# A change to a kernel

A Trainium2 kernel in Tile. Each change is traced through the code before it is run; then its result is given, and at the end why.

## The inputs

From the reference program:

~~~python
D_MODEL = 1024
BATCH = 1
SEQ = 512
DEPTH = 2
DEC_BATCH = 8
DEC_SEQ = 4
PAST_LEN = 4096
PAGE_SIZE = 128
N_MIXERS = 2
POOL_WINDOWS = (2, 4, 8, 16)
POOL_GROUPS = len(POOL_WINDOWS)
POOL_GROUP_DIM = D_MODEL // POOL_GROUPS
POOL_CTX = max(POOL_WINDOWS) - 1
N_HEADS = 8
HEAD_K = 128
HEAD_V = D_MODEL // N_HEADS
F_DIM = N_HEADS * HEAD_K
V_DIM = N_HEADS * HEAD_V
GLA_CHUNK = 64
D_FF = 2816
CONV_W = 3
N_POOL = (DEPTH + 1) // 2
N_HGRN = DEPTH // 2
EPS = 1e-6
kernel_name = "hybrid_pool_hgrn2_convffn_step"
_drawn_inputs = setup_inputs
def setup_inputs(seed: int = 0) -> dict:
    key = jax.random.key(seed)
    ks = jax.random.split(key, 24)
    f32 = jnp.float32
    nrm = lambda k, shape, s: jax.random.normal(k, shape, f32) * s
    return {
        "x_prompt": nrm(ks[0], (BATCH, SEQ, D_MODEL), 1.0),
        "x_sample": nrm(ks[1], (DEC_BATCH, DEC_SEQ, D_MODEL), 1.0),
        "state_pool": nrm(ks[2], (N_POOL, DEC_BATCH, POOL_CTX, D_MODEL), 1.0),
        "state_hgrn": nrm(ks[3], (N_HGRN, DEC_BATCH, N_HEADS, HEAD_K, HEAD_V), 0.5),
        "state_ffn_conv": nrm(ks[4], (DEPTH, DEC_BATCH, CONV_W - 1, 2 * D_FF), 1.0),
        "norm_mix_pre": 1.0 + nrm(ks[5], (DEPTH, D_MODEL), 0.05),
        "norm_mix_post": 1.0 + nrm(ks[6], (DEPTH, D_MODEL), 0.05),
        "norm_ffn_pre": 1.0 + nrm(ks[7], (DEPTH, D_MODEL), 0.05),
        "norm_ffn_post": 1.0 + nrm(ks[8], (DEPTH, D_MODEL), 0.05),
        "pool_w": nrm(ks[9], (N_POOL, POOL_GROUPS, POOL_GROUP_DIM, POOL_GROUP_DIM), POOL_GROUP_DIM ** -0.5),
        "pool_scale": 1.0 + nrm(ks[10], (N_POOL, D_MODEL), 0.1),
        "hgrn_w_in": nrm(ks[11], (N_HGRN, D_MODEL, 2 * F_DIM + 2 * V_DIM), D_MODEL ** -0.5),
        "hgrn_lb_logits": nrm(ks[12], (DEPTH, F_DIM), 0.5),
        "hgrn_gnorm": 1.0 + nrm(ks[13], (N_HGRN, HEAD_V), 0.05),
        "hgrn_w_out": nrm(ks[14], (N_HGRN, V_DIM, D_MODEL), V_DIM ** -0.5),
        "ffn_w_up": nrm(ks[15], (DEPTH, D_MODEL, 2 * D_FF), D_MODEL ** -0.5),
        "ffn_conv_w": nrm(ks[16], (DEPTH, CONV_W, 2 * D_FF), 0.5),
        "ffn_conv_b": nrm(ks[17], (DEPTH, 2 * D_FF), 0.02),
        "ffn_w_down": nrm(ks[18], (DEPTH, D_FF, D_MODEL), D_FF ** -0.5),
    }
def setup_inputs(seed=0):
    import zlib
    import numpy as np
    out = dict(_drawn_inputs(seed))
    spreads = {}
    factors = {}
    for name, (base, spread) in spreads.items():
        noise = np.random.default_rng([zlib.crc32(name.encode()), seed]).standard_normal(out[name].shape)
        drawn = base * np.exp(spread * noise) if base else spread * noise
        out[name] = __import__('jax').numpy.asarray(drawn.astype(out[name].dtype))
    for name, factor in factors.items():
        out[name] = (out[name] * factor).astype(out[name].dtype)
    return out
~~~

## The kernel

This version passes the check below. Parts that the changes do not touch are left out, as marked.

~~~python
from contextlib import ExitStack
import numpy as np
import concourse.bacc as _bacc
import concourse.bass as bass
import concourse.tile as _tile
from concourse import mybir as _mybir
from concourse._compat import with_exitstack
from concourse.bass_utils import run_bass_kernel_spmd
F32 = _mybir.dt.float32
F32R = _mybir.dt.float32r
I32 = _mybir.dt.int32
AF = _mybir.ActivationFunctionType
ALU = _mybir.AluOpType
P = 128
D = 1024
KT = 8
SEQ = 512
NB = 8
NL = 4
NS = NB * NL
TOK = SEQ + NS
HP = SEQ // 2
HS = NS // 2
HT = HP + HS
WIN = (2, 4, 8, 16)
CTX = 15
FF = 2816
NPAIR = FF // P
NH = 8
EPS = 1e-6
PARTS = (8, 7, 7)
LEVELS = (1, 2, 4, 8, 16, 32, 64)
BANDW = tuple(P + w - 1 for w in WIN)
BOFF = tuple(sum(BANDW[:i]) for i in range(4))
BTOT = sum(BANDW)
UW = 2 + SEQ + NB * 6
GRP_D = 4
GRP_U = 6
RS_SEED, RS_S = 1595561600.0, 0.99995631
RS_A, RS_C = -3.180956322605204, 2.9610539841936094
RS_B, RS_D = -0.6773422020261817, 0.9603053427686068
O_MPRE, O_MPOST, O_FPRE, O_FPOST = 0, 16, 32, 48
O_PSC, O_LB, O_GN = 64, 72, 88
O_CW, O_CB = 89, 89 + 264
NPAR = O_CB + 88
C_ID, C_ONE, C_SB, C_MASK, C_BM = 0, 128, 256, 256 + 192, 256 + 192 + 448
NCST = C_BM + NB
class Plan:
    def __init__(self, tc):
        self.tc, self.ops, self.acc, self.tiles, self.tags = tc, [], {}, {}, {}
    def engine(self, name, eng):
        plan = self
        class Engine:
            def __getattr__(self, op):
                return lambda *a, **k: plan.record(name, getattr(eng, op), op, a, k)
        return Engine()
    @staticmethod
    def area(ap):
        if not hasattr(ap, "tensor"):
            ap = ap[tuple(slice(None) for _ in ap.shape)]
        t, (ps, pn), free = ap.tensor, ap.ap[0], ap.ap[1:]
        lo = ap.offset % ps
        hi = lo + sum((n - 1) * st for st, n in free) + 1
        return t, ap.offset // ps, ap.offset // ps + pn, lo, hi
    def hold(self, ap):
        t, p0, p1, lo, hi = self.area(ap)
        w = max(h[0] for h in self.acc[t.name] if h[1] and h[5] < hi and lo < h[6])
        self.held = set(self.ops[w][5])
    held = set()
    def record(self, eng, fn, name, args, kw):
        i = len(self.ops)
        outs = [args[0]] + [kw[k] for k in ("accum_out",) if k in kw]
        ins = [a for a in list(args[1:]) + [v for k, v in kw.items() if k != "accum_out"] if hasattr(a, "shape")]
        preds, slots, firsts = self.held, [], set()
        self.held = set()
        for w, ap in [(False, a) for a in ins] + [(True, a) for a in outs]:
            if not hasattr(ap, "tensor") and not hasattr(ap, "tag"):
                continue
            if str(getattr(ap, "space", "")).endswith(bass.MemoryType.DRAM):
                continue
            t, p0, p1, lo, hi = self.area(ap)
            psum = str(ap.space).endswith(bass.MemoryType.PSUM)
            key = t.name
            if key not in self.tiles:
                self.tiles[key] = [t.tag, []]
                bufs = t.bufs or t.tag_meta.bufs
                self.tags.setdefault(t.tag, [bufs, []])[1].append(key)
                slots.append(key)
            tl = self.tiles[key][1]
            if tl and tl[0] != i:
                firsts.add(tl[0])
            if not tl or tl[-1] != i:
                tl.append(i)
            hist = self.acc.setdefault(key, [])
            keep = []
            for h in hist:
                j, hw, he, q0, q1, l0, h0 = h
                over = q0 < p1 and p0 < q1 and l0 < hi and lo < h0
                bank = psum and he != eng and l0 // 512 <= (hi - 1) // 512 and lo // 512 <= (h0 - 1) // 512
                if j != i and ((over and (w or hw)) or bank):
                    preds.add(j)
                if not (w and j != i and p0 <= q0 and q1 <= p1 and lo <= l0 and h0 <= hi and not psum):
                    keep.append(h)
            keep.append((i, w, eng, p0, p1, lo, hi))
            self.acc[key] = keep[-400:] if psum else keep
        firsts -= preds
        preds |= firsts
        self.ops.append([eng, fn, name, args, kw, preds, slots, self.cost(eng, name, args, kw), firsts])
    @staticmethod
    def cost(eng, name, args, kw):
        out = args[0]
        n = 1
        for v in out.shape[1:]:
            n *= v
        if eng == "PE":
            f32 = str(args[1].dtype).endswith("float32")
            m = 1
            for v in args[1].shape[1:]:
                m *= v
            if name == "transpose":
                return 0.113
            return max(4 * n, 4 * min(m, 128)) / 2400 + 0.008 if f32 else n / 2400 + 0.003
        if name == "dma_start":
            return 0.475 if eng == "SP" else 1.0
        if eng == "ACT":
            return 0.1 + n / 1200 + (0.05 if "scale" in kw else 0)
        if eng == "DVE":
            return 0.065 + n / (1550 if name == "tensor_scalar" else 960) + (0.06 if name.startswith("scalar_t") else 0)
        return 0.05 + n / 400
    def emit(self):
        ops, inf = self.ops, float("inf")
        n = len(ops)
        lat = {}
        names = ("PE", "DVE", "ACT", "POOL", "SP")
        for a in names:
            for b in names:
                lat[a, b] = 0.0 if a == b == "PE" else 0.13 if a == b else 0.18
        extra = [[] for _ in range(n)]
        for bufs, keys in self.tags.values():
            for q in range(bufs, len(keys)):
                extra[self.tiles[keys[q]][1][0]] += self.tiles[keys[q - bufs]][1]
        dma = lambda o: 2.0 + int(np.prod(o[3][0].shape)) * 4 / 359e3
        dur = [o[7] + (dma(o) if o[2] == "dma_start" else 0) for o in ops]
        tail = [0.0] * n
        nextpe = None
        for i in range(n - 1, -1, -1):
            o = ops[i]
            tail[i] += dur[i]
            if o[0] == "PE":
                if nextpe is not None:
                    tail[i] = max(tail[i], dur[i] + tail[nextpe])
                nextpe = i
            for j in set(o[5]) | {e for e in extra[i] if e < i}:
                tail[j] = max(tail[j], tail[i] + lat[ops[j][0], o[0]])
        succ = [[] for _ in range(n)]
        miss = [0] * n
        for i, o in enumerate(ops):
            miss[i] = len(o[5])
            for j in o[5]:
                succ[j].append(i)
        free = {e: 0.0 for e in names}
        dma_free = 0.0
        est = [0.0] * n
        ready = {e: [i for i in range(n) if ops[i][0] == e and not miss[i]] for e in names}
        end = [0.0] * n
        left = {k: len(v[1]) for k, v in self.tiles.items()}
        head = {t: list(v[1]) for t, v in self.tags.items()}
        open_at = {t: [0.0] * v[0] for t, v in self.tags.items()}
        order = []
        def slot_time(i):
            at = 0.0
            need = {}
            for k in ops[i][6]:
                t = self.tiles[k][0]
                c = need.get(t, 0)
                keys = head[t]
                free_n = len(open_at[t])
                if free_n <= c:
                    return inf
                if keys[c] != k and not k.startswith("pr"):
                    ahead = keys[0:keys.index(k)]
                    if t.startswith("t_"):
                        if free_n < 7 or len(ahead) > 60:
                            return inf
                    elif free_n < c + 2 or sum(not a.startswith("pr") for a in ahead) > c:
                        return inf
                at = max(at, sorted(open_at[t])[c])
                need[t] = c + 1
            return at
        for _ in range(n):
            best = None
            for e in names:
                if not ready[e]:
                    continue
                cand = []
                lo = inf
                for i in ready[e]:
                    s = slot_time(i) if ops[i][6] else 0.0
                    if s == inf:
                        continue
                    a = max(est[i], s, free[e])
                    cand.append((a, i))
                    lo = min(lo, a)
                if lo == inf:
                    continue
                if best is None or lo < best[0]:
                    best = (lo, e, cand)
            if best is None:
                for e in names:
                    for i in ready[e]:
                        print("BLK", e, i, ops[i][2], [(k, head[self.tiles[k][0]][:3], len(open_at[self.tiles[k][0]])) for k in ops[i][6]])
            assert best is not None, "no slot"
            lo, e, cand = best
            i = max((c for c in cand if c[0] <= lo + 0.01), key=lambda c: (tail[c[1]], -c[1]))[1]
            at = max(c[0] for c in cand if c[1] == i)
            ready[e].remove(i)
            o = ops[i]
            for k in o[6]:
                t = self.tiles[k][0]
                open_at[t].remove(min(open_at[t]))
                head[t].remove(k)
            free[e] = at + o[7]
            if o[2] == "dma_start":
                st = max(at + o[7] + 0.65, dma_free)
                dma_free = st + dma(o) - 2.0
                end[i] = dma_free + 1.0
            else:
                end[i] = free[e]
            order.append((at, i))
            for j in succ[i]:
                miss[j] -= 1
                est[j] = max(est[j], end[i] + lat[e, ops[j][0]])
                if not miss[j]:
                    ready[ops[j][0]].append(j)
            for k in {x for x in self.uses(i)}:
                left[k] -= 1
                if not left[k]:
                    last = max(end[x] for x in self.tiles[k][1])
                    open_at[self.tiles[k][0]].append(last + 0.1)
        self.order = order
        self.tail, self.end = tail, end
        last, made = {}, {}
        self.made = made
        dep = _mybir.DependencyInfo(_mybir.DependencyClass.NoSync, _mybir.DependencyReason.DATA)
        nc = self.tc.nc
        with self.tc.manual_schedule(engines={e.engine for e in (nc.tensor, nc.vector, nc.scalar, nc.gpsimd, nc.sync)}):
            for _, i in sorted(order):
                o = ops[i]
                r = made[i] = o[1](*o[3], **o[4])
    def uses(self, i):
        if not hasattr(self, "use"):
            self.use = {}
            for k, (_, l) in self.tiles.items():
                for x in l:
                    self.use.setdefault(x, []).append(k)
        return self.use.get(i, [])
@with_exitstack
def trunk_step(ctx: ExitStack, tc: _tile.TileContext, xT, xp, xs, spool, s0, fctx, par, gb0, cst, bands,
               pw, wup, wdn, win, wout, yT, o_pp, o_ps, o_hp, o_hs, o_ff):
    nc = tc.nc
    plan = Plan(tc)
    PE, DVE, ACT, POOL, SP = (plan.engine(*e) for e in (
        ("PE", nc.tensor), ("DVE", nc.vector), ("ACT", nc.scalar), ("POOL", nc.gpsimd), ("SP", nc.sync)))
    one = ctx.enter_context(tc.tile_pool(name="one", bufs=1))
    big = ctx.enter_context(tc.tile_pool(name="big", bufs=1))
    tp = ctx.enter_context(tc.tile_pool(name="tp", bufs=24))
    wp = ctx.enter_context(tc.tile_pool(name="wp", bufs=3))
    rp = ctx.enter_context(tc.tile_pool(name="rp", bufs=2))
    sm = ctx.enter_context(tc.tile_pool(name="sm", bufs=4))
    psp = ctx.enter_context(tc.tile_pool(name="psp", bufs=2, space=bass.MemoryType.PSUM))
    pap = ctx.enter_context(tc.tile_pool(name="pap", bufs=4, space=bass.MemoryType.PSUM))
    def tt(shape=(P, TOK), dt=F32):
        return tp.tile(list(shape), dt, tag="t", name="t")
    def kslot(dt, shape=(P, 2, HT)):
        return tp.tile(list(shape), dt, tag="k", name="k", bufs=KT)
    def ps2():
        return psp.tile([P, 2, 512], F32, tag="ps", name="ps")
    def ps1():
        return pap.tile([P, 512], F32, tag="pa", name="pa")
    stream = []
    for gidx in range(4):
        stream.append((pw[gidx], 4))
    up_i, dn_i = {}, {}
    def add_ffn(li):
        p0 = 0
        for pi, n in enumerate(PARTS):
            for j in range(p0, p0 + n):
                up_i[li, j] = len(stream)
                stream.append((wup[li, j], KT))
                up_i[li, NPAIR + j] = len(stream)
                stream.append((wup[li, NPAIR + j], KT))
            for o in range(KT):
                dn_i[li, pi, o] = len(stream)
                stream.append((wdn[pi][li, o], n))
            p0 += n
    hin_i, hout_i = {}, {}
# ... lines 297 to 300 left out
    for h in range(NH):
        hgrn_order.append(("g", h))
    for kind, h in hgrn_order:
        hin_i[kind, h] = len(stream)
        stream.append((win["qfig".index(kind) * NH + h], KT))
    for o in range(KT):
        hout_i[o] = len(stream)
        stream.append((wout[o], KT))
    add_ffn(1)
    prepared = {}
    special = {}
    nxt = [0]
    def ensure(upto):
        while nxt[0] <= min(upto, len(stream) - 1):
# ... lines 315 to 317 left out
            raw = wp.tile([P, KT * P], F32, tag="raw", name="raw")
            SP.dma_start(raw[:, 0:kc * P], src)
            chunks = []
            for c0 in range(0, kc, 4):
                n = min(4, kc - c0) * P
                if i in special:
                    sp, q = special[i]
                    wh, wl = sp[q + len(chunks)], sp[q + 2 + len(chunks)]
                else:
                    wh = wp.tile([P, 4 * P], F32R, tag="wh", name="wh", bufs=10)
                    wl = wp.tile([P, 4 * P], F32R, tag="wl", name="wl", bufs=10)
                r = raw[:, c0 * P:c0 * P + n]
                ACT.activation(wh[:, 0:n], r, AF.Identity)
                DVE.tensor_tensor(wl[:, 0:n], r, wh[:, 0:n].bitcast(F32), op=ALU.subtract)
                chunks.append((wh, wl))
            prepared[i] = chunks
    def spare_slot(blocks, tag=None):
        if tag is None:
            sp = [kslot(F32R, (P, 4 * P)) for _ in range(8)]
        else:
            t = big.tile([P, 8, 4 * P], F32R, tag=tag, name="sp")
            sp = [t[:, q, :] for q in range(8)]
        for q, i in enumerate(blocks):
            special[i] = (sp, 4 * q)
    LOOK = 3
    def wsl(i, k):
        wh, wl = prepared[i][k // 4]
        s = slice((k % 4) * P, (k % 4 + 1) * P)
        return wh[:, s], wl[:, s]
    def mm3(o, i, k, rH, rL, hf, first, last):
        wh, wl = wsl(i, k)
        PE.matmul(o, wh, rH(k, hf), start=first, stop=False)
        PE.matmul(o, wh, rL(k, hf), start=False, stop=False)
        PE.matmul(o, wl, rH(k, hf), start=False, stop=last)
    def block(i, rH, rL, kc, tick=None):
        t = ps2()
        for k in range(kc):
            for hf in range(2):
                mm3(t[:, hf, 0:HT], i, k, rH, rL, hf, k == 0, k == kc - 1)
                if tick:
                    tick()
        return t
    def group(idx, rH, rL, kc, each, hook=None, hold=(0, 0), pair=0, wide=()):
        for hf in range(2):
            held = []
            os_ = {}
            step = 0
            runs = [range(pair)] if pair and hf == 0 else []
            runs += [[g] for g in range(pair if runs else 0, len(idx))]
            for run in runs:
                for g in run:
                    if hf == 0 and g in wide:
                        if g == wide[0] or wide.index(g) % 2 == 0:
                            two = ps2()
                        os_[g] = two[:, wide.index(g) % 2, 0:HT]
                    else:
                        os_[g] = ps1()[:, 0:HT]
                for k in range(kc):
                    for g in run:
                        mm3(os_[g], idx[g], k, rH, rL, hf, k == 0, k == kc - 1)
                        for act in (hook or {}).get((hf, step), ()):
                            act()
                        step += 1
                for g in run:
                    held.append((g, os_[g]))
                if run[-1] >= hold[hf]:
                    for a in held:
                        each(a[0], a[1], hf)
                    held = []
    prm = one.tile([P, NPAR], F32, name="prm")
    cs = one.tile([P, NCST], F32, name="cs")
    wz = tt((P, 256))
    hx = [tt((P, 512)) for _ in range(2)]
    hy = [tt((P, 512)) for _ in range(2)]
    gb = [tt((P, 512)) for _ in range(2)]
    htok = [[kslot(F32, (P, 512)) for _ in range(2)] for _ in range(4)]
    bf = tt((P, BTOT))
    br = tt((P, BTOT))
    DVE.memset(wz, 0.0)
    for q in range(2):
        DVE.memset(hx[q][32:64, :], 0.0)
        DVE.memset(hx[q][64:P, :], 0.0)
    def load_tok(j):
        for q in range(2):
            SP.dma_start(htok[j][q], xp[j * P:(j + 1) * P, q * 512:(q + 1) * 512])
    load_tok(0)
    SP.dma_start(bf, bands[0])
    load_tok(1)
    for q in range(2):
        for s in range(2):
            POOL.dma_start(hx[q][64 + 32 * s:80 + 32 * s, :], xs[s * 16:(s + 1) * 16, q * 512:(q + 1) * 512])
        POOL.dma_start(gb[q][64:128, :], gb0[:, q * 512:(q + 1) * 512])
    SP.dma_start(prm[:, 0:O_CW], par[:, 0:O_CW])
    SP.dma_start(br, bands[1])
    SP.dma_start(cs[:, 0:C_MASK], cst[:, 0:C_MASK])
    for q in range(2):
        POOL.dma_start(hx[q][0:60, :], spool[0:60, q * 512:(q + 1) * 512])
        POOL.dma_start(hy[q][0:60, :], spool[60:120, q * 512:(q + 1) * 512])
    load_tok(2)
    load_tok(3)
    x = one.tile([P, KT, TOK], F32, name="x")
    ident = cs[:, C_ID:C_ID + P]
    ones = cs[:, C_ONE:C_ONE + P]
    def pcol(off):
        return prm[:, off:off + 1]
    def v2(t):
        return t.rearrange("p (a c) -> p a c", a=2)
    def rstd_into(out, raw, scale, w, z, a, b):
        DVE.tensor_scalar(w, raw, scale * RS_S, EPS * RS_S, op0=ALU.mult, op1=ALU.add)
        DVE.tensor_scalar(z.bitcast(I32), w.bitcast(I32), -0.5, RS_SEED, op0=ALU.mult, op1=ALU.add)
        DVE.tensor_tensor(a, z, z, op=ALU.mult)
        DVE.tensor_tensor(a, a, w, op=ALU.mult)
        DVE.scalar_tensor_tensor(b, a, RS_A, a, op0=ALU.add, op1=ALU.mult)
        DVE.scalar_tensor_tensor(w, a, RS_B, a, op0=ALU.add, op1=ALU.mult)
        DVE.scalar_tensor_tensor(b, b, RS_C, z, op0=ALU.add, op1=ALU.mult)
        DVE.scalar_tensor_tensor(out, w, RS_D, b, op0=ALU.add, op1=ALU.mult)
    def col_rstd(acc_half):
        pz = pap.tile([P, 512], F32, tag="pa", name="pr")
        plan.hold(acc_half)
        DVE.memset(pz[:, 2:3], 1.0)
        for c, n in enumerate((P, P, HS)):
            PE.matmul(pz[0:n, c:c + 1], acc_half[:, c * P:c * P + n], ones[:, 0:1], start=True, stop=True)
        r, w, z, a, b = (sm.tile([P, 3], F32, tag=f"c{q}", name="c") for q in range(5))
        rstd_into(r, pz[:, 0:3], 1.0 / D, w, z, a, b)
# ... lines 442 to 446 left out
    def spread(dg, out_half):
        pb = pap.tile([P, 512], F32, tag="pa", name="pr")
        PE.matmul(pb[:, 0:HT], ones, dg, start=True, stop=True)
        ACT.activation(out_half, pb[:, 0:HT], AF.Identity)
    def tok_rstd(srcs, n, p0):
        sl = slice(p0, p0 + n)
        ss, r, w, z, a, b, s2 = (sm.tile([P, 1], F32, tag=f"q{q}", name="q") if q < 5 + len(srcs) else None
                                 for q in range(7))
        junk = tt((P, 512))
        for q, src in enumerate(srcs):
            ACT.activation(junk[sl, :], src, AF.Square, accum_out=(ss, s2)[q][sl, :])
        if len(srcs) == 2:
            DVE.tensor_tensor(ss[sl, :], ss[sl, :], s2[sl, :], op=ALU.add)
        rstd_into(r[sl, :], ss[sl, :], 1.0 / D, w[sl, :], z[sl, :], a[sl, :], b[sl, :])
        return r
    def tok_tile(j):
        r = tok_rstd(htok[j], P, 0)
        DVE.tensor_scalar(htok[j][0], htok[j][0], r[:, 0:1], None, op0=ALU.mult)
        DVE.tensor_scalar(htok[j][1], htok[j][1], r[:, 0:1], None, op0=ALU.mult)
    def tok_sample():
        sl = slice(64, 112)
        r = tok_rstd([hx[q][sl, :] for q in range(2)], 48, 64)
        for q in range(2):
            DVE.scalar_tensor_tensor(hx[q][sl, :], hx[q][sl, :], r[sl, 0:1], gb[q][sl, :], op0=ALU.mult,
                                     op1=ALU.mult)
    def pool_state():
        for q in range(2):
            lt = tt((P, 512))
            POOL.tensor_tensor(lt[96:128, :], htok[3][q][96:128, :], gb[q][96:128, :], op=ALU.mult)
            POOL.dma_start(o_pp[:, q * 512:(q + 1) * 512], lt[113:128, :])
            for s in range(2):
                plan.hold(R0[:, 0, :])
                POOL.dma_start(o_ps[4 * s:4 * s + 4, CTX - NL:CTX, q * 512:(q + 1) * 512],
                               hx[q][64 + 32 * s:80 + 32 * s, :])
        plan.hold(R0[:, 0, :])
        POOL.dma_start(o_ps[:, 0:CTX - NL, :], spool.rearrange("(b c) d -> b c d", c=CTX)[:, NL:CTX, :])
    xh = big.tile([P, KT, 2, HT], F32R, tag="P0", name="xh")
    xl = big.tile([P, KT, 2, HT], F32R, tag="P1", name="xl")
    def getx(t):
        if isinstance(t, list):
            return lambda k, hf: t[k][:, hf, :]
        return lambda k, hf: t[:, k, hf, :]
    class Residual:
        def __init__(self, mget, acc, gpost, gnext, oh=None, ol=None, rnext=None):
            self.a = (mget, acc, gpost, gnext, oh, ol)
            self.rnext = rnext
            self.accn = None if gnext is None else tt()
        def start_a(self, hf):
            self.dg = col_rstd(v2(self.a[1])[:, hf, :])
        def start_b(self, hf):
            mget, acc, gpost, gnext, oh, ol = self.a
            rpost = tt((P, HT))
            spread(self.dg, rpost)
            an = None if gnext is None else v2(self.accn)[:, hf, :]
            sqs = {}
            def low(k):
                xk = v2(x[:, k, :])[:, hf, :]
                DVE.scalar_tensor_tensor(getx(ol)(k, hf), xk, pcol(gnext + k), oh[:, k, hf, :].bitcast(F32),
                                         op0=ALU.mult, op1=ALU.subtract)
                if k:
                    POOL.tensor_tensor(an, an, sqs.pop(k), op=ALU.add)
            def upd(k):
                t = tt((P, HT))
                DVE.scalar_tensor_tensor(t, mget(k, hf), pcol(gpost + k), rpost, op0=ALU.mult, op1=ALU.mult)
                return t
            t = upd(0)
            for k in range(KT):
                xk = v2(x[:, k, :])[:, hf, :]
                tn = upd(k + 1) if k + 1 < KT else None
                (POOL if gnext is None and k % 2 else DVE).tensor_tensor(xk, xk, t, op=ALU.add)
                t = tn
                if gnext is None:
                    SP.dma_start(v2(yT[:, k, :])[:, hf, :], xk)
                    continue
                ACT.activation(oh[:, k, hf, :], xk, AF.Identity, scale=pcol(gnext + k))
                if k == 0:
                    ACT.activation(an, xk, AF.Square)
                else:
                    sqs[k] = tt((P, HT))
                    ACT.activation(sqs[k], xk, AF.Square)
                    low(k - 1)
            if gnext is not None:
                low(KT - 1)
        def end_a(self, hf):
            self.de = col_rstd(v2(self.accn)[:, hf, :])
        def end_b(self, hf):
            spread(self.de, self.rnext[:, hf, :])
        def hooks(self):
            return {(0, 0): [lambda: self.start_a(1), lambda: self.end_a(0)], (0, 3): [lambda: self.end_b(0)],
                    (0, 7): [lambda: self.start_b(1)],
                    (0, 11): [lambda: self.end_a(1)], (0, 27): [lambda: self.end_b(1)]}
    R0 = rp.tile([P, 2, HT], F32, tag="R", name="R0")
    bs = ps1()
    for _ in range(10):
        PE.matmul(bs[:, 256:512], wz[:, 0:P], wz, start=True, stop=True)
    bankA = [ps2(), ps2()]
    def region(bank):
        return lambda f: bank[f // 4][:, (f // 2) % 2, (f % 2) * HP:(f % 2 + 1) * HP]
    def bmat(j, w, a, b):
        t = bf if j == 0 else br
        return t[:, BOFF[w] + a:BOFF[w] + b]
    def lhs(j, f):
        return htok[j][f // 4][:, (f % 4) * P:(f % 4 + 1) * P]
    def band(j, reg):
        for f in range(KT):
            w = f // 2
            r = reg(f)
            n = BANDW[w]
            if j % 2 == 0:
                PE.matmul(r[:, 0:n], lhs(j, f), bmat(j, w, 0, n), start=(f % 2 == 0 and j == 0),
                          stop=False, skip_group_check=True)
            else:
                PE.matmul(r[:, P:2 * P], lhs(j, f), bmat(j, w, 0, P), start=False, stop=(f % 2 == 1),
                          skip_group_check=True)
    def spill():
        for f in range(KT):
            w = f // 2
            n = BANDW[w]
            PE.matmul(regB(f)[:, 0:n - P], lhs(1, f), bmat(1, w, P, n), start=(f % 2 == 0),
                      stop=False, skip_group_check=True)
    def samples():
        for f in range(KT):
            o = bs[:, f * 32:(f + 1) * 32]
            fs = slice((f % 4) * P, (f % 4 + 1) * P)
            w = C_SB + (f // 2) * 48
            PE.matmul(o, hx[f // 4][0:112, fs], cs[0:112, w:w + 32], start=True, stop=False,
                      skip_group_check=True)
            PE.matmul(o[:, 16:32], hy[f // 4][0:60, fs], cs[0:60, w + 32:w + 48], start=False, stop=True,
                      skip_group_check=True)
        bsv = bs[:, 0:256].rearrange("p (f s t) -> p f s t", f=KT, s=2)
        ACT.activation(xh[:, :, :, HP:HT], bsv, AF.Identity)
        DVE.tensor_tensor(xl[:, :, :, HP:HT], bsv, xh[:, :, :, HP:HT].bitcast(F32), op=ALU.subtract)
    def evac_p(src, f, hf):
        dst_h, dst_l = xh[:, f, hf, 0:HP], xl[:, f, hf, 0:HP]
        ACT.activation(dst_h, src, AF.Identity, scale=pcol(O_MPRE + f))
        DVE.scalar_tensor_tensor(dst_l, src, pcol(O_MPRE + f), dst_h.bitcast(F32), op0=ALU.mult,
                                 op1=ALU.subtract)
    def project(hf, os=range(KT)):
        for o in os:
            gi, oc = o // 2, o % 2
            wh, wl = prepared[gi][0]
            d = ps1()[:, 0:HT]
            for kk in range(2):
                s = slice(kk * 256 + oc * P, kk * 256 + (oc + 1) * P)
                k = 2 * gi + kk
                PE.matmul(d, wh[:, s], xh[:, k, hf, :], start=(kk == 0), stop=False)
                PE.matmul(d, wh[:, s], xl[:, k, hf, :], start=False, stop=False)
                PE.matmul(d, wl[:, s], xh[:, k, hf, :], start=False, stop=(kk == 1))
            m = mp[:, o, hf, :]
            ACT.activation(m, d, AF.Identity, scale=pcol(O_PSC + o))
            if o == 0:
                ACT.activation(v2(accp)[:, hf, :], d, AF.Square, scale=pcol(O_PSC + o))
            else:
                sq = tt((P, HT))
                ACT.activation(sq, d, AF.Square, scale=pcol(O_PSC + o))
                (POOL if hf and o < KT - 2 else DVE).tensor_tensor(v2(accp)[:, hf, :], v2(accp)[:, hf, :], sq, op=ALU.add)
    mp = big.tile([P, KT, 2, HT], F32, tag="P2", name="mp")
    accp = tt()
# ... lines 605 to 615 left out
    for k in range(KT):
        SP.dma_start(x[:, k, :], xT[:, k, :])
    resp = Residual(getx(mp), accp, O_MPOST, O_FPRE, xh, xl, R0)
    resp.start_a(0)
# ... lines 620 to 627 left out
    for f in (0, 2, 4, 6, 1, 3, 5, 7):
        evac_p(regB(f), f, 1)
    plan.hold(v2(accp)[:, 0, :])
    SP.dma_start(prm[:, O_CW:], par[:, O_CW:])
    plan.hold(v2(accp)[:, 0, :])
    SP.dma_start(cs[:, C_MASK:], cst[:, C_MASK:])
    spare_slot([up_i[0, 2], up_i[0, NPAIR + 2]])
    def ffn(li, XH, XL, res, enter, mtile, leave, n_ahead):
        R = res.rnext
        cst_t = rp.tile([P, 2 * NPAIR * 18], F32, tag="fst", name="fst", bufs=1)
        if li == 0:
            plan.hold(v2(accp)[:, 0, :])
        SP.dma_start(cst_t[:, 0:2 * NPAIR * 16], fctx[li])
        cv = cst_t[:, 0:2 * NPAIR * 16].rearrange("p (j b c) -> p j b c", b=NB, c=2)
        pv = cst_t[:, 2 * NPAIR * 16:].rearrange("p (j c) -> p j c", c=2)
# ... lines 643 to 645 left out
        def cw(tap, j):
            return pcol(O_CW + (li * 3 + tap) * 44 + j)
        def new_u(j):
            u = tt((P, UW))
            us = u[:, 2 + SEQ:UW].rearrange("p (b c) -> p b c", c=6)
            POOL.memset(u[:, 0:2], 0.0)
            POOL.tensor_copy(us[:, :, 0:2], cv[:, j])
            return u, us
        def evac_half(u, us, o, hf):
            DVE.tensor_tensor(u[:, 2 + hf * HP:2 + (hf + 1) * HP], o[:, 0:HP], Rp[:, hf, :], op=ALU.mult)
            DVE.tensor_tensor(us[:, 4 * hf:4 * hf + 4, 2:6], o[:, HP:HT].rearrange("p (b t) -> p b t", t=NL),
                              Rs[:, hf], op=ALU.mult)
        def evac_full(u, us, ps):
            DVE.tensor_tensor(u[:, 2:2 + SEQ].rearrange("p (a c) -> p a c", a=2), ps[:, :, 0:HP], Rp, op=ALU.mult)
            DVE.tensor_tensor(us[:, :, 2:6].rearrange("p (a b) t -> p a b t", a=2),
                              ps[:, :, HP:HT].rearrange("p a (b t) -> p a b t", t=NL), Rs, op=ALU.mult)
        def conv(u, us, j):
            POOL.tensor_copy(cv[:, j], us[:, :, 4:6])
            POOL.tensor_copy(pv[:, j], u[:, SEQ:SEQ + 2])
            c = tt((P, UW))
            n = UW - 2
            ACT.activation(c[:, 2:UW], u[:, 2:UW], AF.Identity, bias=pcol(O_CB + li * 44 + j), scale=cw(2, j))
            DVE.scalar_tensor_tensor(c[:, 2:UW], u[:, 1:UW - 1], cw(1, j), c[:, 2:UW], op0=ALU.mult, op1=ALU.add)
            DVE.scalar_tensor_tensor(c[:, 2:UW], u[:, 0:n], cw(0, j), c[:, 2:UW], op0=ALU.mult, op1=ALU.add)
            return c
# ... lines 671 to 684 left out
            def sv(t):
                return t[:, 2 + SEQ:UW].rearrange("p (a b c) -> p a b c", a=2, c=6)[:, :, :, 2:6]
# ... lines 687 to 693 left out
        def do_down(pi, o, src, hf):
            if o == 0 and pi == 2 and acc[0] is None:
                acc[0] = tt()
            sl = slice(0, 2) if hf is None else slice(hf, hf + 1)
# ... lines 698 to 708 left out
            else:
                sq = tt()
                s = v2(sq)[:, sl, :]
                ACT.activation(s, m, AF.Square)
                (POOL if o < KT - GRP_D else DVE).tensor_tensor(a, a, s, op=ALU.add)
        p0 = 0
        for pi, n in enumerate(PARTS):
            j0 = p0
            blocks = []
# ... lines 718 to 723 left out
                def each(g, o, hf):
                    if hf == 0:
                        us_[g] = new_u(first[g])
                    evac_half(*us_[g], o, hf)
                    if hf == 1:
                        finish(*us_[g], first[g])
                        ensure(up_i[li, first[g]] + GRP_U)
                group([up_i[li, j] for j in first], rH, rL, KT, each, enter(res), (4, 2), 2,
                      (2, 3, 4, 5) if li == 0 else (0, 1, 2, 3))
            for j in blocks:
# ... lines 734 to 738 left out
                finish(u, us, j)
            yH = lambda k, hf: ys[j0 + k][0][:, hf, :]
            yL = lambda k, hf: ys[j0 + k][1][:, hf, :]
            i0, i1 = dn_i[li, pi, 0], dn_i[li, pi, 1]
            ensure(i1 + LOOK - 1)
# ... lines 744 to 756 left out
            if pi == 2:
                last = [dn_i[li, pi, o] for o in range(KT - GRP_D, KT)]
                ahead = last[-1] + n_ahead
                if n_ahead:
                    spare_slot([last[-1] + 1, last[-1] + 2])
                ensure(ahead)
                def each_d(g, o, hf):
                    do_down(2, KT - GRP_D + g, o, hf)
                    if hf == 1:
                        ensure(ahead + 1 + g)
                nres = []
                def hk():
                    nres.append(leave(acc[0]))
                    nres[0].start_a(0)
                group(last, yH, yL, n, each_d, {(1, 0): [hk], (1, 3): [lambda: nres[0].start_b(0)]})
                SP.dma_start(o_ff[li], cst_t)
            p0 += n
        return nres[0]
    m0 = big.tile([P, KT, 2, HT], F32, tag="P2", name="m0")
    lbm = one.tile([P, 8, KT], F32, name="lbm")
    def lower_bounds():
        l0, l1 = prm[:, O_LB:O_LB + 8], prm[:, O_LB + 8:O_LB + 16]
        DVE.tensor_tensor(lbm[:, 0, :], l0, l1, op=ALU.max)
        DVE.tensor_tensor(lbm[:, 1, :], l0, lbm[:, 0, :], op=ALU.subtract)
        DVE.tensor_tensor(lbm[:, 2, :], l1, lbm[:, 0, :], op=ALU.subtract)
        ACT.activation(lbm[:, 1:3, :], lbm[:, 1:3, :], AF.Exp)
        DVE.tensor_tensor(lbm[:, 3, :], lbm[:, 1, :], lbm[:, 2, :], op=ALU.add)
        DVE.reciprocal(lbm[:, 4, :], lbm[:, 3, :])
        DVE.tensor_tensor(lbm[:, 1, :], lbm[:, 1, :], lbm[:, 4, :], op=ALU.mult)
        DVE.tensor_tensor(lbm[:, 2, :], lbm[:, 2, :], lbm[:, 4, :], op=ALU.mult)
        DVE.tensor_tensor(lbm[:, 3, :], lbm[:, 1, :], lbm[:, 2, :], op=ALU.add)
        DVE.tensor_tensor(lbm[:, 5, :], lbm[:, 3, :], lbm[:, 1, :], op=ALU.subtract)
        DVE.tensor_scalar(lbm[:, 6, :], lbm[:, 5, :], -1.0, 1.0, op0=ALU.mult, op1=ALU.add)
    def leave0(acc):
        lower_bounds()
        return Residual(getx(m0), acc, O_FPOST, O_MPRE + 8, xh, xl, R1)
    R1 = rp.tile([P, 2, HT], F32, tag="R", name="R1")
    def enter0(res):
        return {(0, 0): [lambda: project(1), lambda: res.start_a(1), lambda: res.end_a(0)],
                (0, 3): [lambda: res.start_b(1)], (0, 7): [lambda: res.end_b(0)],
                (0, 27): [lambda: res.end_a(1)], (0, 39): [lambda: res.end_b(1)], (1, 0): [pool_state]}
    res0 = ffn(0, xh, xl, resp, enter0, m0, leave0, 2)
    idx = [hin_i[b] for b in hgrn_order[:GRP_U]]
    ensure(idx[-1])
    oh = big.tile([P, KT, 2, HT], F32R, tag="P2", name="oh")
    ol = [None] * NH
    hd = {}
    qm = one.tile([P, NB * 36], F32, name="qm")
    DVE.memset(qm, 0.0)
    def proj(ps, kind):
        u = tt()
        if kind == "g":
            DVE.tensor_tensor(v2(u), ps[:, :, 0:HT], R1, op=ALU.mult)
            return u
        DVE.tensor_tensor(u[:, 0:SEQ].rearrange("p (a c) -> p a c", a=2), ps[:, :, 0:HP], R1[:, :, 0:HP], op=ALU.mult)
        DVE.tensor_tensor(samp2(u), ps[:, :, HP:HT], R1[:, :, HP:HT], op=ALU.mult)
        return u
    def do_f(fx, h):
        F = tt()
        K = tt()
        ACT.activation(F, fx, AF.Sigmoid)
        ACT.activation(K, fx, AF.Sigmoid, scale=-1.0)
        DVE.tensor_scalar(F, F, lbm[:, 6, h:h + 1], lbm[:, 5, h:h + 1], op0=ALU.mult, op1=ALU.add)
        DVE.tensor_scalar(K, K, lbm[:, 6, h:h + 1], None, op0=ALU.mult)
        hd[h] = {"F": F, "K": K}
    def do_q(qx, h):
        q = tt()
        ACT.activation(q, qx, AF.Sigmoid)
        DVE.scalar_tensor_tensor(q, qx, float(P) ** -0.5, q, op0=ALU.mult, op1=ALU.mult)
        hd[h]["q"] = q
    def do_i(v, h):
        hd[h]["v"] = v
    def chunk(t, c):
        return t[:, c * P:(c + 1) * P]
    def samp(t):
        return t[:, SEQ:TOK]
    def samp2(t):
        return samp(t).rearrange("p (a c) -> p a c", a=2)
    def attention(h):
# ... lines 836 to 838 left out
        def load():
            st["s0"] = [tt((P, 4, P)) for _ in range(2)]
            for s in range(2):
                POOL.dma_start(st["s0"][s], s0[:, h, 4 * s:4 * s + 4, :])
        def stacked(out, t):
            t3 = sm.tile([P, 3, NS], F32, tag="t3", name="t3", bufs=2)
            ACT.activation(t3, samp(t).unsqueeze(1).broadcast_to([P, 3, NS]), AF.Identity)
            PE.transpose(out[0:96, 0:P], t3.rearrange("p a c -> p (a c)"), ident)
        def transposes():
# ... lines 848 to 851 left out
            V = tt((P, 4, P))
            ACT.activation(V, pt.rearrange("p (c e) -> p c e", c=4), AF.Identity)
            VV = tt((P, 2, P))
# ... lines 855 to 859 left out
        def diag():
            pd, pd2 = ps1(), ps1()
            for c in range(4):
                PE.matmul(pd[:, c * P:(c + 1) * P], chunk(K, c), chunk(q, c), start=True, stop=True)
            PE.matmul(pd2[0:NS, 0:NS], samp(K), samp(q), start=True, stop=True)
            A = tt((P, 4, P))
            DVE.tensor_tensor(A, pd.rearrange("p (c t) -> p c t", c=4),
                              ident.unsqueeze(1).broadcast_to([P, 4, P]), op=ALU.mult)
            As = sm.tile([P, NS], F32, tag="As", name="As", bufs=2)
# ... lines 869 to 873 left out
        def oddv(t, w):
            return t.rearrange("p (n r w) -> p n r w", r=2, w=w)
        def level(li):
# ... lines 877 to 880 left out
            if w >= 32:
                for j in range(0, P, 2 * w):
                    for c in range(4):
                        PE.matmul(pl[j:j + w, c * w:(c + 1) * w], chunk(K, c)[:, j:j + w],
                                  chunk(q, c)[:, j + w:j + 2 * w], start=True, stop=True)
                    ACT.activation(st["A"][j:j + w, :, j + w:j + 2 * w],
                                   pl[j:j + w, 0:4 * w].rearrange("p (c t) -> p c t", c=4), AF.Identity)
            else:
                for c in range(4):
                    PE.matmul(pl[:, c * 64:(c + 1) * 64].rearrange("p (n w) -> p n w", w=w), chunk(K, c),
                              oddv(chunk(q, c), w)[:, :, 1, :], start=True, stop=True)
                mk = cs[:, C_MASK + li * 64:C_MASK + (li + 1) * 64].bitcast(I32)
                if smp:
                    PE.matmul(pl[0:NS, 256:256 + HS].rearrange("p (n w) -> p n w", w=w), samp(K),
                              oddv(samp(q), w)[:, :, 1, :], start=True, stop=True)
                mk4 = mk.rearrange("p (n w) -> p n w", w=w).unsqueeze(1).broadcast_to([P, 4, nb, w])
                Av = st["A"].rearrange("p c (n r w) -> p c n r w", r=2, w=w)[:, :, :, 1, :]
# ... lines 898 to 941 left out
        def states():
            pu = ps1()
            for c in range(4):
                PE.matmul(pu[:, c * P:(c + 1) * P], st["Kt"][:, c, :], st["V"][:, c, :], start=True, stop=True)
            S = tt((P, 4, P))
            ACT.activation(S[:, 0, :], pu[:, 0:P], AF.Identity)
            for c in range(1, 4):
                DVE.scalar_tensor_tensor(S[:, c, :], S[:, c - 1, :], st["F"][:, c:c + 1], pu[:, c * P:(c + 1) * P],
                                         op0=ALU.mult, op1=ALU.add)
            POOL.dma_start(o_hp[:, h, :], S[:, 3, :])
            st["S"] = S
        def output():
# ... lines 954 to 967 left out
            ss, r, w, z, a, b = (sm.tile([P, 5], F32, tag=f"o{q}", name="o", bufs=2) for q in range(6))
# ... lines 969 to 990 left out
        def back():
            pq, pq2 = ps1(), ps1()
            for c in range(4):
                PE.transpose(pq[:, c * P:(c + 1) * P], st["on"][:, c, :], ident)
            PE.transpose(pq2[:, 0:NS], st["ons"][0:NS], ident[0:NS, 0:NS])
            o = kslot(F32)
            ACT.activation(o[:, :, 0:HP], pq.rearrange("p (a t) -> p a t", a=2), AF.Identity)
            ACT.activation(o[:, :, HP:HT], pq2[:, 0:NS].rearrange("p (a t) -> p a t", a=2), AF.Identity)
            hd[h]["on"] = o
        return [load, transposes, diag] + [lambda li=li: level(li) for li in range(len(LEVELS))] + \
            [ktrans, states, output, sstates, back]
    def do_g(gx, h):
        sg = tt()
        ACT.activation(sg, gx, AF.Sigmoid)
        DVE.scalar_tensor_tensor(sg, gx, pcol(O_GN), sg, op0=ALU.mult, op1=ALU.mult)
        DVE.tensor_tensor(v2(sg), hd[h]["on"], v2(sg), op=ALU.mult)
        ACT.activation(oh[:, h], v2(sg), AF.Identity)
        ol[h] = kslot(F32R)
        DVE.tensor_tensor(ol[h], v2(sg), oh[:, h].bitcast(F32), op=ALU.subtract)
    DO = {"f": do_f, "q": do_q, "i": do_i, "g": do_g}
# ... lines 1011 to 1013 left out
    def tick():
        pace[0] += pace[1]
        while pace[0] >= 1.0:
            pace[0] -= 1.0
            if pending:
                pending.pop(0)()
    ut = {}
    def each_p(g, o, hf):
        if hf == 0:
            ut[g] = tt()
        DVE.tensor_tensor(ut[g][:, hf * HP:(hf + 1) * HP], o[:, 0:HP], R1[:, hf, 0:HP], op=ALU.mult)
        DVE.tensor_tensor(samp2(ut[g])[:, hf, :], o[:, HP:HT], R1[:, hf, HP:HT], op=ALU.mult)
        if hf == 1:
            kind, h = hgrn_order[g]
            DO[kind](ut[g], h)
            if kind == "i":
                pending.extend(attention(h))
            ensure(idx[g] + GRP_U)
# ... lines 1032 to 1045 left out
    mo = big.tile([P, KT, 2, HT], F32, tag="P0", name="mo")
    acc1 = tt()
    tiles = {}
# ... lines 1049 to 1073 left out
    last = [hout_i[o] for o in range(KT - GRP_D, KT)]
    spare_slot([up_i[1, 0], up_i[1, NPAIR]], "P1")
    ensure(last[-1] + 2)
    def each_o(g, o, hf):
        do_out(KT - GRP_D + g, o, hf)
        if hf == 1:
            ensure(last[-1] + 3 + g)
    R2 = rp.tile([P, 2, HT], F32, tag="R", name="R2")
    res1 = Residual(getx(mo), acc1, O_MPOST + 8, O_FPRE + 8, oh, ol, R2)
    group(last, rH, rL, KT, each_o, {(1, 0): [lambda: res1.start_a(0)], (1, 3): [lambda: res1.start_b(0)]})
    m1 = big.tile([P, KT, 2, HT], F32, tag="P0", name="m1")
# ... lines 1085 to 1117 left out
def _cols(a):
    a = np.asarray(a)
    return np.ascontiguousarray(a.reshape(-1, P).T)
def kernel(**inputs):
    a = {k: np.asarray(v) for k, v in inputs.items()}
    xp, xs = a["x_prompt"][0], a["x_sample"].reshape(NS, D)
    order = np.concatenate([xp[:HP], xs[:HS], xp[HP:], xs[HS:]], axis=0)
# ... lines 1125 to 1130 left out
    def blocks(w, kc):
        k, m = w.shape[-2:]
        lead = w.shape[:-2]
        r = w.reshape(*lead, k // P, P, m // P, P)
        n = len(lead)
        r = r.transpose(*range(n), n + 2, n + 1, n, n + 3)
        return np.ascontiguousarray(r.reshape(*lead, m // P, P, kc * P))
# ... lines 1138 to 1156 left out
    ap = {k: nc.dram_tensor(k, v.shape, _mybir.dt.from_np(v.dtype), kind="ExternalInput").ap()
          for k, v in arrays.items()}
    op = {k: nc.dram_tensor(k, s, F32, kind="ExternalOutput").ap() for k, s in outs.items()}
# ... lines 1160 to 1179 left out
~~~

## The check

Each version is built for the chip and then run in the instruction-level simulator with its race detector on. The run must end, and the outputs must be finite and agree with the reference within bounds. A version can fail by a data race, a semaphore race, a deadlock, NaN or inf, wrong values, a read of memory that it has not written, or a refusal by the build. The simulator fills memory that was never written with NaN and refuses most reads of bytes that still belong to an earlier tile. Tile gives a tile its slot at its first write; tiles of one tag take their slots in the order in which the code first writes them, while other ready work may be reordered; a deadlock over slots is found when the kernel is built.

## Change 1, to the kernel above

~~~diff
--- before.py
+++ after.py
@@ -118,23 +118,27 @@
             for v in args[1].shape[1:]:
                 m *= v
             if name == "transpose":
-                return 0.113
-            return max(4 * n, 4 * min(m, 128)) / 2400 + 0.008 if f32 else n / 2400 + 0.003
+                return 0.11
+            return max(4 * n, 4 * min(m, 128)) / 2400 + 0.005 if f32 else n / 2400 + 0.003
         if name == "dma_start":
-            return 0.475 if eng == "SP" else 1.0
+            return 0.475 if eng == "SP" else 1.04
+        ins = [a for a in list(args[1:]) + list(kw.values()) if hasattr(a, "shape")]
+        cols = sum(all(v == 1 for v in a.shape[1:]) for a in ins) if n > 1 else 0
+        psum = any(str(getattr(a, "space", "")).endswith(bass.MemoryType.PSUM) for a in ins)
         if eng == "ACT":
-            return 0.1 + n / 1200 + (0.05 if "scale" in kw else 0)
+            return (0.0515 if psum else 0.0935) + n / 1200 + 0.0935 * cols
         if eng == "DVE":
-            return 0.065 + n / (1550 if name == "tensor_scalar" else 960) + (0.06 if name.startswith("scalar_t") else 0)
-        return 0.05 + n / 400
+            if name == "memset":
+                return 0.01 + n / 960
+            return 0.069 + n / (1920 if name == "tensor_scalar" and not psum else 960) + 0.06 * cols
+        return 0.13 + n / 475
     def emit(self):
         ops, inf = self.ops, float("inf")
         n = len(ops)
-        lat = {}
+        lat = {"ACT": (0.25, 0.14, 0.0, 0.17), "DVE": (0.22, 0.127, 0.128, 0.155), "PE": (0.0, 0.2, 0.2, 0.2),
+               "POOL": (0.31, 0.1, 0.15, 0.0), "SP": (0.0,) * 5}
         names = ("PE", "DVE", "ACT", "POOL", "SP")
-        for a in names:
-            for b in names:
-                lat[a, b] = 0.0 if a == b == "PE" else 0.13 if a == b else 0.18
+        lat = {(a, b): lat[a][q] if q < len(lat[a]) else 0.0 for a in names for q, b in enumerate(names)}
         extra = [[] for _ in range(n)]
         for bufs, keys in self.tags.values():
             for q in range(bufs, len(keys)):
@@ -223,7 +227,7 @@
             if o[2] == "dma_start":
                 st = max(at + o[7] + 0.65, dma_free)
                 dma_free = st + dma(o) - 2.0
-                end[i] = dma_free + 1.0
+                end[i] = dma_free + 0.91
             else:
                 end[i] = free[e]
             order.append((at, i))
@@ -239,14 +243,38 @@
                     open_at[self.tiles[k][0]].append(last + 0.1)
         self.order = order
         self.tail, self.end = tail, end
+        print("planned", max(end))
         last, made = {}, {}
         self.made = made
         dep = _mybir.DependencyInfo(_mybir.DependencyClass.NoSync, _mybir.DependencyReason.DATA)
         nc = self.tc.nc
         with self.tc.manual_schedule(engines={e.engine for e in (nc.tensor, nc.vector, nc.scalar, nc.gpsimd, nc.sync)}):
-            for _, i in sorted(order):
+            for _, i in sorted(order + self.fillers(order, end)):
+                if i < 0:
+                    self.filler()
+                    continue
                 o = ops[i]
                 r = made[i] = o[1](*o[3], **o[4])
+    def fillers(self, order, end):
+        if not self.filler:
+            return []
+        ops, key = self.ops, self.fill_bank.name
+        mine = [i for i in self.tiles[key][1]]
+        pe = sorted((t, i) for t, i in order if ops[i][0] == "PE")
+        stop = max(t for t, i in pe if i in mine)
+        others = {i: t for t, i in order if i in mine and ops[i][0] != "PE"}
+        lo = min((max(end[j] for j in ops[i][5]) for i in others), default=stop)
+        hi = max((end[i] for i in others), default=stop) + 0.3
+        out, last = [], 0.0
+        for t, i in pe:
+            at = last
+            while at + 0.13 < min(t, stop):
+                if at + 0.13 < lo or at > hi:
+                    out.append((at, -1))
+                at += 0.115
+            last = max(last, end[i])
+        return out
+    filler = None
     def uses(self, i):
         if not hasattr(self, "use"):
             self.use = {}
@@ -386,7 +414,7 @@
                     held = []
     prm = one.tile([P, NPAR], F32, name="prm")
     cs = one.tile([P, NCST], F32, name="cs")
-    wz = tt((P, 256))
+    wz = one.tile([P, 64], F32, name="wz")
     hx = [tt((P, 512)) for _ in range(2)]
     hy = [tt((P, 512)) for _ in range(2)]
     gb = [tt((P, 512)) for _ in range(2)]
@@ -537,8 +565,10 @@
                     (0, 11): [lambda: self.end_a(1)], (0, 27): [lambda: self.end_b(1)]}
     R0 = rp.tile([P, 2, HT], F32, tag="R", name="R0")
     bs = ps1()
-    for _ in range(10):
-        PE.matmul(bs[:, 256:512], wz[:, 0:P], wz, start=True, stop=True)
+    def warm(eng):
+        eng.matmul(bs[0:64, 256:320], wz, wz, start=True, stop=True)
+    warm(PE)
+    plan.filler, plan.fill_bank = lambda: warm(nc.tensor), plan.area(bs)[0]
     bankA = [ps2(), ps2()]
     def region(bank):
         return lambda f: bank[f // 4][:, (f // 2) % 2, (f % 2) * HP:(f % 2 + 1) * HP]
@@ -793,6 +823,7 @@
     R1 = rp.tile([P, 2, HT], F32, tag="R", name="R1")
     def enter0(res):
         return {(0, 0): [lambda: project(1), lambda: res.start_a(1), lambda: res.end_a(0)],
+                (0, 5): [lambda: warm(PE)],
                 (0, 3): [lambda: res.start_b(1)], (0, 7): [lambda: res.end_b(0)],
                 (0, 27): [lambda: res.end_a(1)], (0, 39): [lambda: res.end_b(1)], (1, 0): [pool_state]}
     res0 = ffn(0, xh, xl, resp, enter0, m0, leave0, 2)
~~~

### Trace

1. The hunks in order.
- `cost`: new estimates for transpose, fp32 matmul, POOL DMA, ACT, DVE, memset and POOL; new locals `ins`, `cols`, `psum`. No buffer.
- `emit` head: `lat` becomes a table by engine pair.
- DMA completion estimate: `+ 1.0` becomes `+ 0.91`.
- `emit` tail: a print; emission now walks `sorted(order + self.fillers(order, end))`, and an index below 0 calls `self.filler()`. New method `fillers`, class attribute `filler = None`.
- `wz`: from a `tt((P, 256))` slot of tag "t" to its own `one.tile([P, 64])`.
- The ten opening matmuls into `bs[:, 256:512]` become one `warm(PE)` into `bs[0:64, 256:320]`; `plan.filler` calls `warm(nc.tensor)` directly, outside `record`. PSUM bank of `bs`, tag "pa".
- `enter0`: hook `(0, 5)` adds a recorded `warm(PE)`, which lengthens the life of `bs`.

2. Cost code. `ins` takes arguments with a `shape`; floats and enums have none. `cols` counts operands whose later dims are all 1, and a `[P, 1]` access pattern qualifies. `all` over bools and `sum` give an integer. Every branch returns a positive number: the smallest DVE memset is `0.01 + n / 960`. So a dependent operation always gets a planned time strictly after its producer's, and real operations still sort behind their predecessors. This closes.

3. The `lat` table. The comprehension reads the old dict before the name is rebound. PE, DVE, ACT and POOL have four entries, and `q < len(lat[a])` sends q = 4 to 0.0. SP has five. For the key (DVE, PE), q = 0, which gives 0.22. All 25 pairs exist, so there is no KeyError.

4. Operand legality of `warm`. `wz` is `[128, 64]` fp32, both stationary and moving: K = 128, M = 64, N = 64. The output `bs[0:64, 256:320]` is 64 partitions by 64 fp32 columns, bytes 1024 to 1280 of a 2 KiB bank. The Trainium skill's PSUM page limits a matmul to one bank, and that holds. `DVE.memset(wz, 0.0)` covers all of the new tile, but its place in the emitted order has to be checked.

5. Do the fillers respect that memset? A filler is not recorded, so it has no `preds`; only its time places it. In `fillers`, `out, last = [], 0.0`, and `pe` starts with the earliest PE operation. Every recorded PE operation needs data. The opening `warm(PE)` needs the memset of `wz`, which costs 0.01 + 64/960 = 0.0767, so it ends at 0.0767 at the earliest. Adding 0.22 gives t >= 0.2967. Other PE operations wait for DMA results, for example `htok` and `bf`, whose end includes at least 0.475 + 0.65 + 0.91.

6. First trip of the loop: `at = 0.0`, test `0.0 + 0.13 < min(0.2967, stop)`. `stop` is the time of the latest PE operation that touches `bs`, so at least 0.2967. The test is true. The inner test is `at + 0.13 < lo`. `lo` is the smallest predecessor-completion time over the non-PE users of `bs`, the ACT and DVE evacuations in `samples`. Those follow the sample matmuls, which need `hx` from DMAs and `tok_sample`, so `lo` is microseconds. 0.13 < lo holds, and `(0.0, -1)` is appended.

7. Second trip: 0.115 + 0.13 = 0.245 < 0.2967, so `(0.115, -1)` is appended. Third trip: 0.23 + 0.13 = 0.36, which stops with the earliest possible t. If the scheduler picks an `hx` memset before the `wz` one, t grows and there are more early fillers.

8. Where does `(0.0, -1)` land? `sorted` compares tuples. The memset of `wz` has time 0.0 at the earliest and index i >= 0. Since -1 < i, the filler comes before it, and before every recorded operation. The emission loop calls `self.filler()` first, which issues `nc.tensor.matmul(bs[0:64, 256:320], wz, wz, ...)`. At that point nothing has written `wz`.

9. Can Tile's own tracking rescue it? Tile derives dependencies from the emitted sequence. A read emitted ahead of the write gives at most a write-after-read edge: the memset would wait for the filler, not the reverse. `wz` is a fresh tile in `one` and gets its slot at its first write, so the first matmul reads a tile that has neither contents nor a slot. `lo` and `hi` guard only the readers of `bs`; no line bounds the fillers from below by the end of the `wz` memset. The suspicion becomes a failure.

10. Middle trip, the PSUM bits. `samples` issues `start=True` from `hx`, then `start=False` from `hy` into columns 16:32. A filler with `start=True` clears the written bits over the whole bank for the quadrants of partitions 0 to 63, as the Trainium skill's PSUM page states. The guard `at + 0.13 < lo` admits fillers between those two matmuls if PE idles over 0.13 there; `lo` is the end of the sample matmuls, not their start. The `hy` product would then overwrite instead of add. Whether such a gap exists depends on planned times that cannot be formed here, because the order of the opening calls is left out. Possible wrong values, not certain.

11. Last trip and slots. `stop` is the latest PE use of `bs`, so after the last `warm` no filler is emitted and a later owner of the bank is not touched. In the first FFN group, "pa" holds `bs`, g0 and g1, leaving one of four slots for `project` and the `pr` tiles, each released after its own reads. The `(0, 5)` warm waits only for earlier `bs` uses, so it can always release the fourth. No cycle shows. Its output columns 256:320 are not read by anyone.

12. Space: `wz` costs 64 * 4 = 256 bytes per partition in `one`, and the "t" tag keeps its 24 slots. Growth is small.

13. The left-out parts (lines 605 to 615, the bodies of `ffn` and `ensure`) do not bear on step 8, since index -1 at time 0.0 sorts first whatever they hold. Ranking: the filler emitted before `DVE.memset(wz, 0.0)` is certain on every plan and is met at the very first instruction; the cleared bits of step 10 are only possible and come later. The forecast is a read of memory never written. A refusal of the slotless read by the build is the nearest alternative form of the same fault, and NaN from the product the next.

Verdict before the run: it reads memory that it has not written, or goes out of bounds (chance of passing: 5 in 100).

### Result

The version read memory that it had not written, or went out of bounds.

~~~text
RuntimeError: Attempt to read data for sbuf tensor wz_81 (id: 8) accessed memory that's uninitialized
~~~

## Trying a fix

Steps 8 and 9 found it: `wz_81` in the message is the `wz` tile, read by the filler at `(0.0, -1)`. A repair can start fillers after the recorded `warm(PE)`. The window of step 10 in the same method is mended too.

~~~diff
--- before.py
+++ after.py
@@ -264,7 +264,7 @@
         stop = max(t for t, i in pe if i in mine)
         others = {i: t for t, i in order if i in mine and ops[i][0] != "PE"}
-        lo = min((max(end[j] for j in ops[i][5]) for i in others), default=stop)
+        lo = min((t for t, i in pe if i in mine and not ops[i][4]["stop"]), default=stop)
         hi = max((end[i] for i in others), default=stop) + 0.3
-        out, last = [], 0.0
+        out, last = [], min(end[i] for t, i in pe if i in mine)
         for t, i in pe:
             at = last
~~~

`firsts` orders every user of `bs` after the recorded `warm(PE)`, itself after the memset, so each filler now follows both. `lo` is now the first `hx` matmul, the only kind with `stop=False`, so no filler splits a pair. What remains is the new plan itself: changed costs may place a later `hx` matmul before an `hy` one, or tighten the slots of tag "pa" while `bs` lives longer. Those risks look moderate. Chance of passing: 77 in 100.

The patched version passed the check.

The pass confirms that with both hunks no read of unwritten `wz` is left in the simulator; the patched version was not run on a chip. The `last` hunk cures the fault and gives up only fillers before the end of the recorded `warm(PE)`. The `lo` hunk gives up fillers during the sample matmuls. No run tested it alone, so neither its need nor its effect is proven.

## Why change 1 failed

The deciding rule, from the code and the message, is that a read must follow its write in the emitted program: tracking in emitted order can only make a later memset wait for an earlier read. Before the change, the ten opening matmuls went through `record`, which made the memset of `wz` their predecessor.

On a chip the early product would use stale bytes, but it lands in `bs[0:64, 256:320]`, which no printed line reads before another write, and `start=True` overwrites there. By the printed code only the checker objects; a chip was not run.

The trace in hindsight. The forecast was right. Steps 5 to 8 decided it, and their numbers hold: 0.0767, 0.2967, and fillers at 0.0 and 0.115 but not at 0.23 with the earliest possible time. Step 9 says the matmul reads a tile with "neither contents nor a slot": the build went through and the simulator names an SBUF tensor, so in the run only the contents were missing. That also settles step 13's doubt about a build refusal. Step 10's second fault rested on planned times and left-out call order, and no run showed it. The patched version closes that window with its new `lo`, so its pass does not tell whether a filler would have fallen between a sample pair.

To carry over. When a change inserts instructions by planned time outside the recorder that supplies dependencies, check that the earliest insertion sorts after the write of every operand it reads, tie-breaking index included.
